# A change to a kernel

A Trainium2 kernel in Tile. Each change is traced through the code before it is run; then its result is given, and at the end why.

## The inputs

From the reference program:

~~~python
D_MODEL = 1024
BATCH = 1
SEQ = 512
DEPTH = 2
PLE_DIM = 256
HEAD_DIM = 64
N_Q_HEADS = 16
N_KV_HEADS = 4
Q_PER_KV = N_Q_HEADS // N_KV_HEADS
WINDOW = 128
BLOCK = 128
ROPE_THETA = 10000.0
ATT_Q = N_Q_HEADS * HEAD_DIM
ATT_KV = N_KV_HEADS * HEAD_DIM
RW_HEADS = 16
RW_HEAD = 64
RW_DIM = RW_HEADS * RW_HEAD
DECAY_RANK = 64
ICLR_RANK = 64
GATE_RANK = 160
RW_SHIFT_COLS = 3 * RW_DIM + DECAY_RANK + ICLR_RANK + GATE_RANK
D_IN = ATT_Q + 2 * ATT_KV + RW_SHIFT_COLS + 2 * D_MODEL
FFN_DIM = 2816
CONV_W = 3
NORM_EPS = 1e-6
GN_EPS = 64e-5
kernel_name = 'hybrid_swa_sink_rwkv7_convffn_ple'
_drawn_inputs = setup_inputs
def setup_inputs(seed: int = 0) -> dict:
    key = jax.random.key(seed)
    ks = iter(jax.random.split(key, 40))
    def nrm(shape, scale):
        return jax.random.normal(next(ks), shape, jnp.float32) * scale
    def gain(n):
        return 1.0 + nrm((DEPTH, n), 0.05)
    L = DEPTH
    return {
        'x': nrm((BATCH, SEQ, D_MODEL), 1.0),
        'p': nrm((DEPTH, BATCH, SEQ, PLE_DIM), 1.0),
        'positions': jnp.broadcast_to(jnp.arange(SEQ, dtype=jnp.int32)[None], (BATCH, SEQ)),
        'norm_mix_pre': gain(D_MODEL),
        'w_in': nrm((L, D_MODEL, D_IN), D_MODEL ** -0.5),
        'att_sinks': nrm((L, N_Q_HEADS), 0.5),
        'w_o_att': nrm((L, ATT_Q, D_MODEL), ATT_Q ** -0.5),
        'rw_mu': jax.random.uniform(next(ks), (L, RW_SHIFT_COLS), jnp.float32),
        'rw_w0': nrm((L, RW_DIM), 0.5),
        'rw_w2': nrm((L, DECAY_RANK, RW_DIM), DECAY_RANK ** -0.5),
        'rw_a0': nrm((L, RW_DIM), 0.5),
        'rw_a2': nrm((L, ICLR_RANK, RW_DIM), ICLR_RANK ** -0.5),
        'rw_g2': nrm((L, GATE_RANK, RW_DIM), GATE_RANK ** -0.5),
        'rw_k_k': 0.85 + nrm((L, RW_DIM), 0.1),
        'rw_k_a': 1.0 + nrm((L, RW_DIM), 0.1),
        'rw_r_k': nrm((L, RW_HEADS, RW_HEAD), 0.1),
        'rw_gn_w': gain(RW_DIM),
        'rw_gn_b': nrm((L, RW_DIM), 0.01),
        'w_o_rw': nrm((L, RW_DIM, D_MODEL), RW_DIM ** -0.5),
        'w_out': nrm((L, D_MODEL, D_MODEL), D_MODEL ** -0.5),
        'norm_mix_post': gain(D_MODEL),
        'norm_ffn_pre': gain(D_MODEL),
        'w_up': nrm((L, D_MODEL, 2 * FFN_DIM), D_MODEL ** -0.5),
        'conv_w': nrm((L, CONV_W, 2 * FFN_DIM), CONV_W ** -0.5),
        'conv_b': nrm((L, 2 * FFN_DIM), 0.01),
        'w_down': nrm((L, FFN_DIM, D_MODEL), FFN_DIM ** -0.5),
        'norm_ffn_post': gain(D_MODEL),
        'w_ple': nrm((L, PLE_DIM, D_MODEL), PLE_DIM ** -0.5),
        'w_ple_gate': nrm((L, D_MODEL, D_MODEL), D_MODEL ** -0.5),
        'norm_ple': gain(D_MODEL),
    }
def setup_inputs(seed=0):
    import zlib
    import numpy as np
    out = dict(_drawn_inputs(seed))
    spreads = {}
    factors = {'att_sinks': 4.558, 'rw_gn_b': 5.219, 'conv_b': 4.903}
    for name, (base, spread) in spreads.items():
        noise = np.random.default_rng([zlib.crc32(name.encode()), seed]).standard_normal(out[name].shape)
        drawn = base * np.exp(spread * noise) if base else spread * noise
        out[name] = __import__('jax').numpy.asarray(drawn.astype(out[name].dtype))
    for name, factor in factors.items():
        out[name] = (out[name] * factor).astype(out[name].dtype)
    return out
~~~

## The kernel

This version passes the check below. Parts that the changes do not touch are left out, as marked.

~~~python
from contextlib import ExitStack
import numpy as np
import concourse.bass as bass
import concourse.tile as tile
from concourse import mybir
from concourse._compat import with_exitstack
from concourse.masks import make_identity
F32 = mybir.dt.float32
F32R = mybir.dt.float32r
I32 = mybir.dt.int32
AF = mybir.ActivationFunctionType
ALU = mybir.AluOpType
AX = mybir.AxisListType
PSUM = bass.MemoryType.PSUM
DRAM = bass.MemoryType.DRAM
P = 128
T = 512
DM = 1024
KT = DM // P
C = 64
NC = T // C
NB = T // P
TH = T // 2
PRIO = 3000
HALVES = (slice(0, TH), slice(TH, T))
FF = 2816
FT = FF // P
NORM_EPS = 1e-6
GN_EPS = 64e-5
DECAY = float(np.exp(-0.5))
NEG = -1e30
RSQRT_SEED = 1597463007.0
V_NAMES = [
# ... lines 34 to 38 left out
V_OFF = {}
# ... lines 40 to 43 left out
NV = _o
class Ctx:
    pass
class Trunk:
    def __init__(self, ctx, tc, a, out, L, dbg):
# ... lines 49 to 51 left out
        self.cls = "x"
        self.pre = {}
        self.lo_eng = nc.vector
        self.const = ctx.enter_context(tc.tile_pool(name="const", bufs=1))
        self.wpool = ctx.enter_context(tc.tile_pool(name="wpool", bufs=1))
        self.small = ctx.enter_context(tc.tile_pool(name="small", bufs=4))
        self.sp = ctx.enter_context(tc.tile_pool(name="spool", bufs=1))
        self.psm = ctx.enter_context(tc.tile_pool(name="psm", bufs=1, space=PSUM))
        self.pst = ctx.enter_context(tc.tile_pool(name="pst", bufs=2, space=PSUM))
        self.pss = ctx.enter_context(tc.tile_pool(name="pss", bufs=3, space=PSUM))
        self.dram = ctx.enter_context(tc.tile_pool(name="dram", bufs=1, space=DRAM))
        const = self.const
        self.ident = const.tile([P, P], F32, name="ident")
        make_identity(nc, self.ident)
        self.ones1 = const.tile([P, 1], F32, name="ones1")
        nc.vector.memset(self.ones1, 1.0)
    def constants(self):
        nc, const, ident = self.nc, self.const, self.ident
        self.blockones = const.tile([P, P], F32, name="blockones")
# ... lines 71 to 73 left out
        self.ind2 = const.tile([P, 2], F32, name="ind2")
# ... lines 75 to 77 left out
        self.smask = const.tile([P, T], F32, name="smask")
        nc.gpsimd.memset(self.smask, 1.0)
        nc.gpsimd.memset(self.smask.rearrange("p (c t) -> p c t", t=C)[:, :, 0:1], 0.0)
        self.amask = const.tile([P, P], F32, name="amask")
# ... lines 82 to 87 left out
        self.ST = [const.tile([P, 2, 2, 64], F32, name=f"ST{i}") for i in range(2)]
        for t_ in self.ST:
            nc.gpsimd.memset(t_, 0.0)
    def att_constants(self, ap):
        nc = self.nc
        self.tmask = ap.tile([P, 2 * P], F32, name="tmask")
        nc.gpsimd.memset(self.tmask, 0.0)
        nc.gpsimd.affine_select(out=self.tmask, in_=self.tmask, pattern=[[-1, 2 * P]], base=P,
                                channel_multiplier=1, compare_op=ALU.is_ge, fill=NEG)
        nc.gpsimd.affine_select(out=self.tmask, in_=self.tmask, pattern=[[1, 2 * P]], base=-1,
                                channel_multiplier=-1, compare_op=ALU.is_ge, fill=NEG)
    def dump(self, name, ap, idx=None):
        if name in self.dbg:
            self.nc.sync.dma_start(self.dbg[name] if idx is None else self.dbg[name][idx], ap)
    def PM(self, cls="m"):
        if cls == "x":
            self.nx = (self.nx + 1) % 3
            cls = "mmf"[self.nx]
        return self.psm.tile([P, T], F32, name="p" + cls, tag="p" + cls, bufs={"m": 2, "f": 1}[cls])
    def PT(self, name="tp"):
        return self.pst.tile([P, T], F32, name=name, tag="tp")
    def PS(self, name="sc"):
        return self.pss.tile([P, T], F32, name=name, tag="sc")
    def dma(self, out, in_):
        return self.nc.sync.dma_start(out=out, in_=in_)
    def act(self, out, in_, func=AF.Copy, **kw):
        return self.nc.scalar.activation(out=out, in_=in_, func=func, **kw)
    def tt(self, out, in0, in1, op):
        return self.nc.vector.tensor_tensor(out=out, in0=in0, in1=in1, op=op)
    def ts(self, out, in0, s1, s2=None, op0=ALU.mult, op1=ALU.add):
        return self.nc.vector.tensor_scalar(out=out, in0=in0, scalar1=s1, scalar2=s2, op0=op0, **({} if s2 is None else {"op1": op1}))
    def stt(self, out, in0, s, in1, op0, op1):
        return self.nc.vector.scalar_tensor_tensor(out=out, in0=in0, scalar=s, in1=in1, op0=op0, op1=op1)
    def load_w(self, src, kn, width=P, cls="m", low=None):
        if cls == "x":
            self.nw = (self.nw + 1) % 2
            cls = "mf"[self.nw]
        nb = {"m": (2, 3, 3), "f": (1, 2, 2)}[cls]
        w = self.wpool.tile([P, kn, width], F32, name="w", tag="w" + cls, bufs=nb[0])
        self.dma(w, src)
        wh = self.wpool.tile([P, kn, width], F32R, name="wh", tag="wh" + cls, bufs=nb[1])
        self.act(wh, w)
        if low is not None:
            for lw in low:
                self.lo_eng.tensor_tensor(out=wh[lw], in0=w[lw], in1=wh[lw].bitcast(F32), op=ALU.subtract)
            kn = low[0][1].start
            if kn == 0:
                return wh, None
            w, wh_ = w[:, :kn], wh
            wh = wh[:, :kn]
        wl = self.wpool.tile([P, kn, width], F32R, name="wl", tag="wl" + cls, bufs=nb[2])
        self.lo_eng.tensor_tensor(out=wl, in0=w, in1=wh.bitcast(F32), op=ALU.subtract)
        return (wh if low is None else wh_), wl
    def raw_w(self, src, width, A):
        res = []
        n, k0 = src.shape[1], 0
        while k0 < n:
            kn = min(4, n - k0)
            w = A("raw").rearrange("p (k x) -> p k x", k=4)[:, :kn, :width]
            self.last_raw = self.dma(w, src[:, k0:k0 + kn, :]).ins
            res.append(w)
            k0 += kn
        return res
    def split_raw(self, raws, A):
        res = []
        for w in raws:
            kn, width = w.shape[1:]
            wh, wl = (A(x, F32R).rearrange("p (k x) -> p k x", k=4)[:, :kn, :width] for x in ("kwh", "kwl"))
            self.act(wh, w)
            self.lo_eng.tensor_tensor(out=wl, in0=w, in1=wh.bitcast(F32), op=ALU.subtract)
            res += [(wh[:, k], wl[:, k]) for k in range(kn)]
        return res
    def load_wk(self, src, width=P):
        res = []
        n = src.shape[1]
        for k0 in range(0, n, 4):
            kn = min(4, n - k0)
            wh, wl = self.load_w(src[:, k0:k0 + kn, :], kn, width, self.cls)
            res += [(wh[:, k], wl[:, k]) for k in range(kn)]
        return res
    def proj_half(self, ps, ws, act, hs):
        n = len(act)
        for k in range(n):
            self.mm3(ps[:, hs], ws[k], tuple(x[:, hs] for x in act[k]), k == 0, k == n - 1)
    def lead(self, jobs, act, A):
        raws = [self.raw_w(src, width, A) for _, src, width in jobs]
        yield
        out = []
        for i, (key, src, width) in enumerate(jobs):
            ps = self.PS("lead") if i < 3 else self.PM("m")
            out.append((key, ps, width, self.split_raw(raws[i], A)))
            self.proj_half(ps[:width], out[-1][3], act, HALVES[0])
        yield
        for key, ps, width, ws in out:
            self.proj_half(ps[:width], ws, act, HALVES[1])
        self.pre = {key: ps for key, ps, _, _ in out}
        yield
    def split(self, src, hi, lo):
        self.act(hi, src)
        self.tt(lo, src, hi.bitcast(F32), ALU.subtract)
        return hi, lo
    def mm3(self, ps, lhs, rhs, start, stop):
        (wh, wl), (ah, al) = lhs, rhs
        mm = self.nc.tensor.matmul
        mm(ps, wh, ah, start=start, stop=False)
        mm(ps, wh, al, start=False, stop=False)
        mm(ps, wl, ah, start=False, stop=stop)
    def proj(self, src, act, width=P, cls=None, key=None):
        if key in self.pre:
            return self.pre.pop(key)
        cls = cls or self.cls
        ps = self.PM(cls)
        n, k0 = len(act), 0
        while k0 < n:
            kn = min(4, n - k0)
            wh, wl = self.load_w(src[:, k0:k0 + kn, :], kn, width, cls)
            for k in range(kn):
                self.mm3(ps[:width], (wh[:, k], wl[:, k]), act[k0 + k], k0 + k == 0, k0 + k == n - 1)
            k0 += kn
        return ps
    def rsqrt(self, v, shape, name):
        y = self.small.tile(shape, F32, name=name + "y")
        self.ts(y.bitcast(I32), v.bitcast(I32), -0.5, RSQRT_SEED)
        t = self.small.tile(shape, F32, name=name + "t")
        for _ in range(3):
            self.tt(t, y, y, ALU.mult)
            self.stt(t, t, -0.5, v, ALU.mult, ALU.mult)
            self.stt(y, t, 1.5, y, ALU.add, ALU.mult)
        return y
    def rstd_half(self, acc, eps, hs):
        nc = self.nc
        ps = self.PT("ssq")
        for b in range(2):
            nc.tensor.matmul(ps[:, b:b + 1], acc[:, hs.start + b * P:hs.start + (b + 1) * P], self.ones1, start=b == 0, stop=b == 1)
        v = self.small.tile([P, 2], F32, name="nv")
        self.ts(v, ps[:, 0:2], 1.0 / DM, eps)
        y = self.rsqrt(v, [P, 2], "nr")
        pb = self.PT("rstd")
        for b in range(2):
            nc.tensor.matmul(pb[:, b * P:(b + 1) * P], y[:, b:b + 1].broadcast_to([P, P]), self.ident, start=True, stop=True)
        return pb[:, 0:TH]
    def addsq(self, acc, src, hs, first, N, eng=None):
        if first:
            return self.act(acc[:, hs], src, AF.Square)
        q = N("sq")
        i = self.act(q[:, hs], src, AF.Square)
        (eng or self.nc.vector).tensor_tensor(out=acc[:, hs], in0=acc[:, hs], in1=q[:, hs], op=ALU.add)
        return i
    def pre_sq(self, xs, N, hs):
        acc = N("acc")
        for k in range(KT):
            i = self.addsq(acc, xs[k][:, hs], hs, k == 0, N)
        self.last_sq = i.ins
        return acc
    def pre_norm(self, xs, acc, g, N, hb, hs):
        rs = self.rstd_half(acc, NORM_EPS, hs)
        for k in range(KT):
            t = N("hn")
            self.stt(t[:, hs], xs[k][:, hs], g[:, k:k + 1], rs, ALU.mult, ALU.mult)
            hi, lo = (x[:, hs] for x in hb[k])
            self.last_hi = self.act(hi, t[:, hs]).ins
            self.tt(lo, t[:, hs], hi.bitcast(F32), ALU.subtract)
    def post_norm(self, ys, acc, g, eps, xs, hs):
        rs = self.rstd_half(acc, eps, hs)
        for k in range(KT):
            self.stt(ys[k][:, hs], ys[k][:, hs], g[:, k:k + 1], rs, ALU.mult, ALU.mult)
            self.nc.gpsimd.tensor_tensor(out=xs[k][:, hs], in0=xs[k][:, hs], in1=ys[k][:, hs], op=ALU.add)
    def dt(self, name, n=DM):
        return self.dram.tile([n, T], F32, name=name)
    @staticmethod
    def row(t, k):
        return t[k * P:(k + 1) * P, :]
    @staticmethod
    def alloc(pool, tag, bufs):
        def f(name, dt=F32):
            return pool.tile([P, T], dt, name=name, tag=tag, bufs=bufs)
        return f
    def load_vec(self, l):
        vec = self.const.tile([P, NV], F32, name="vec", bufs=1)
        self.dma(vec, self.a["vecs"][l])
        def vv(n):
            o, c = V_OFF[n]
            return vec[:, o:o + c]
        self.vv = vv
    def derived(self, n, s1, s2, name):
        t = self.const.tile([P, V_OFF[n][1]], F32, name=name, bufs=1)
        self.ts(t, self.vv(n), s1, s2)
        return t
    def shift(self, ps, n, col, t, parts=P):
        mu = self.vv("mu_" + n)[:parts, col:col + 1]
        self.act(t[:parts], ps[:parts], scale=self.om[n][:parts, col:col + 1])
        self.stt(t[:parts, 1:], ps[:parts, :T - 1], mu, t[:parts, 1:], ALU.mult, ALU.add)
        return t
    def trig(self, N, csd):
        nc = self.nc
        freq = self.const.tile([P, 2], F32, name="freq")
# ... lines 284 to 291 left out
        c3 = float(np.float32(2 * np.pi - c1 - c2))
        for x, (off, add) in enumerate(((0.0, 0.0), (0.25, float(np.pi / 2)))):
            kr, ki, rr = N("kr"), N("ki", I32), N("rr")
            self.ts(kr, ang, float(1 / (2 * np.pi)), off)
            nc.vector.tensor_copy(out=ki, in_=kr)
            nc.vector.tensor_copy(out=kr, in_=ki)
            self.stt(rr, kr, -c1, ang, ALU.mult, ALU.add)
            self.stt(rr, kr, -c2, rr, ALU.mult, ALU.add)
            self.stt(rr, kr, -c3, rr, ALU.mult, ALU.add)
            if add:
                self.ts(rr, rr, add, op0=ALU.add)
            self.ts(rr, rr, 3.1415925, -3.1415925, ALU.min, ALU.max)
            self.act(rr, rr, AF.Sin)
            if x == 0:
                self.ts(rr, rr, freq[:, 1:2])
            self.dma(self.row(csd, x), rr)
    def lora(self, l, N, W):
        a, h = self.a, self.h
        wa = self.shift(self.proj(a["w_wa"][l], h, key="wa"), "wa", 0, N("wa"))
        self.act(wa[0:64], wa[0:64], AF.Tanh)
        self.wa = []
        lo = W("wal", F32R)
        for rows in (slice(0, 64), slice(64, 128)):
            hh = W("wah", F32R)
            for r2 in (slice(0, 64), slice(64, 128)):
                self.act(hh[r2], wa[rows])
            self.tt(lo[rows], wa[rows], hh[rows].bitcast(F32), ALU.subtract)
            self.wa.append((hh, lo[rows], rows))
        sg = []
        for i, parts in enumerate((P, 32)):
            t = self.shift(self.proj(a["w_g1" if i == 0 else "w_g2"][l], h, width=parts, key="g%d" % i), "g", i, N("sg"), parts)[:parts]
            self.act(t, t, AF.Tanh, scale=0.5)
            self.ts(t, t, 1.0, 0.5, ALU.add, ALU.mult)
            if i == 0:
                sg.append(self.split(t, N("sgh", F32R), N("sgl", F32R)))
            else:
                st = N("sgs", F32R)
                self.act(st[0:32], t)
                self.act(st[64:96], t)
                self.tt(st[32:64], t, st[0:32].bitcast(F32), ALU.subtract)
                sg.append(st[0:96])
        self.gd = self.dt(f"gd{l}")
        for j in range(8):
            gw = self.load_w(a["w_g"][l, j], 2, low=((slice(64, 96), slice(1, 2)),))
            gp = self.PM()
            self.mm3(gp, (gw[0][:, 0], gw[1][:, 0]), sg[0], True, False)
# ... lines 338 to 341 left out
    def attention(self, l, ap, N, F):
        nc, a, h, small = self.nc, self.a, self.h, self.small
        Q, V, O = self.alloc(ap, "Q", 10), self.alloc(ap, "V", 2), self.alloc(ap, "O", 8)
        cosT, sinT = (self.alloc(ap, "cs", 2)(n) for n in ("cosT", "sinT"))
        self.dma(sinT, self.row(self.csd, 0))
        self.dma(cosT, self.row(self.csd, 1))
        def rope(ps, early=False):
            q, t = Q("q"), N("qs")
            if early:
                self.act(q, ps)
                ps = q
            for b in range(4):
                self.act(t[b * 32:b * 32 + 32], ps[(b ^ 1) * 32:(b ^ 1) * 32 + 32])
            self.tt(q, ps, cosT, ALU.mult)
            self.tt(t, t, sinT, ALU.mult)
            self.tt(q, q, t, ALU.add)
            return q
        kT = [rope(self.proj(a["w_k_att"][l, j], h, key="k%d" % j), True) for j in range(2)]
        vps = [self.PM() for _ in range(2)]
        for kq in range(4):
            wv = self.load_w(a["w_v_att"][l, :, kq * 2:(kq + 1) * 2, :], 2, 256)
            for tt in range(NB):
                o_ = vps[tt // 2][:, (tt % 2) * 256:(tt % 2 + 1) * 256]
                for k2 in range(2):
                    hh, hl = (x[:, tt * P:(tt + 1) * P] for x in h[kq * 2 + k2])
                    first = kq == 0 and k2 == 0 and tt % 2 == 0
                    last = kq == 3 and k2 == 1 and tt % 2 == 1
                    nc.tensor.matmul(o_, hh, wv[0][:, k2], start=first, stop=False)
                    nc.tensor.matmul(o_, hh, wv[1][:, k2], start=False, stop=False)
                    nc.tensor.matmul(o_, hl, wv[0][:, k2], start=False, stop=last)
        vt = [V("vt").rearrange("p (b x) -> p b x", b=2) for _ in range(2)]
        for i in range(2):
            self.act(vt[i], vps[i].rearrange("p (b x) -> p b x", b=2))
        qT = []
        self.atd = self.dt(f"atd{l}")
        sink = self.vv("sink").rearrange("p (g i) -> p g i", g=2)
        live = []
        for gp in range(2):
            for j in range(4):
                qT.append(rope(self.proj(a["w_q"][l, gp * 4 + j], h)))
                self.dump("qT", qT[-1], gp * 4 + j)
            o = [O("o") for _ in range(4)]
            for n in range(NB):
                live.append(self.attend(gp, n, qT, kT, vt, o, sink[:, gp], N))
                next(live[-1])
                if len(live) > 1:
                    next(live[-2]); next(live[-2])
                    live = live[-1:]
        for it in live:
            for _ in it:
                pass
        self.tad = self.dt(f"tad{l}")
        self.gate(l, "w_ga", F, self.tad)
    def att_out(self, l, F, o_act):
        self.mad = self.dt(f"mad{l}")
        for m in range(KT):
            t = F("ta")
            self.dma(t, self.row(self.tad, m))
            ps = self.proj(self.a["w_oa"][l, m], o_act)
            self.stt(t, t, 1.0, ps, ALU.add, ALU.mult)
            self.dma(self.row(self.mad, m), t)
    def attend(self, gp, n, qT, kT, vt, o, sink, N):
        nc, small = self.nc, self.small
        kb = [n] if n == 0 else [n - 1, n]
        KW = P * len(kb)
        tm = self.tmask[:, P:] if n == 0 else self.tmask
        mx = small.tile([P, 8], F32, name="mx")
        sm = [N("sm") for _ in range(4)]
        for ih in range(2):
            for par in range(2):
                r_ = slice(par * 64, par * 64 + 64)
                sc = self.PT("scores")
                for x in range(2):
                    i = 2 * ih + x
                    scv = sc[:, x * 256:x * 256 + KW]
                    nc.tensor.matmul(scv, qT[gp * 4 + i][r_, n * P:(n + 1) * P], kT[gp][r_, kb[0] * P:(n + 1) * P],
                                     start=True, stop=True)
                for x in range(2):
                    i = 2 * ih + x
                    c_ = 2 * i + par
                    scv = sc[:, x * 256:x * 256 + KW]
                    nc.vector.tensor_tensor_reduce(out=sm[i][:, par * 256:par * 256 + KW], in0=scv, in1=tm, scale=1.0,
                                                   scalar=NEG, op0=ALU.add, op1=ALU.max, accum_out=mx[:, c_:c_ + 1])
        m_, nm, es, den, rec = (small.tile([P, 8], F32, name=x) for x in ("m_", "nm", "es", "den", "rec"))
        self.stt(m_, mx, 0.125, sink, ALU.mult, ALU.max)
        self.ts(nm, m_, -1.0)
        self.tt(es, sink, m_, ALU.subtract)
        yield
        self.act(es, es, AF.Exp)
        vs = [(2 * i + par, sm[i][:, par * 256:par * 256 + KW]) for i in range(4) for par in range(2)]
        for c_, v_ in vs:
            self.act(v_, v_, AF.Exp, scale=0.125, bias=nm[:, c_:c_ + 1], accum_out=den[:, c_:c_ + 1])
        self.tt(den, den, es, ALU.add)
        nc.vector.reciprocal(out=rec, in_=den)
        for c_, v_ in vs:
            self.ts(v_, v_, rec[:, c_:c_ + 1])
        yield
        ov = self.PS("ov")
        for par in range(2):
            pts = []
            for b in range(len(kb)):
                tp = self.PS("pT")
                for i in range(4):
                    nc.tensor.transpose(tp[:, i * P:(i + 1) * P], sm[i][:, par * 256 + b * P:par * 256 + (b + 1) * P], self.ident)
                pt = N("pt")
                self.act(pt, tp)
                pts.append(pt)
            g_ = (2 * gp + par) * 64
            for b in range(len(kb)):
                nc.tensor.matmul(ov[par * 64:par * 64 + 64], vt[kb[b] // 2][:, kb[b] % 2, g_:g_ + 64], pts[b],
                                 start=b == 0, stop=b == len(kb) - 1)
        for i in range(4):
            self.act(o[i][:, n * P:(n + 1) * P], ov[:, i * P:(i + 1) * P])
        if n == NB - 1:
            for i in range(4):
                self.dump("o", o[i], gp * 4 + i)
                self.dma(self.row(self.atd, gp * 4 + i), o[i])
        yield
    def rwkv(self, l, rp):
        self.od = []
        R = Ctx()
        R.T = self.alloc(rp, "T", 7)
        R.U = self.alloc(rp, "U", 3)
        self.scr = rp.tile([64, 2, 256], F32, name="scr")
        R.rp = rp
        self.bvd = self.dt(f"bvd{l}")
        R.yact = []
        for grp in range(4):
            self.rwkv_group(l, grp, R)
        return R
    def rwkv_prep(self, l, j, gi, R, X2, DC, ssp, nd):
        nc, a, h, vv, dv, rp = self.nc, self.a, self.h, self.vv, self.dv, R.rp
        NP_ = 32
# ... lines 475 to 477 left out
        def ch(t):
            return t.rearrange("p (c t) -> p c t", t=C)
# ... lines 480 to 494 left out
        q.AR = rp.tile([P, NC, 2, C], F32, name="AR", tag="AR", bufs=4)
        av, rv = q.AR[:, :, 0, :], q.AR[:, :, 1, :]
        bk = [rp.tile([P, T], F32, name="bk", tag="bk", bufs=4) for _ in range(2)]
        def bkv(x, hf):
            return bk[hf].rearrange("p (c x t) -> p c x t", x=2, t=C)[:, :, x, :]
        sq = Tm("kksq")
        self.act(sq, k, AF.Square, scale=vv("k_k")[:, c1])
# ... lines 502 to 522 left out
        q.AM = [rp.tile([P, NC, P], F32, name="AM", tag="AM", bufs=8) for _ in range(2)]
# ... lines 524 to 536 left out
        for hf in range(2):
# ... lines 538 to 543 left out
            t = rp.tile([P, 4, P], F32, name="bkT", tag="bkT", bufs=6)
# ... lines 545 to 558 left out
    def rwkv_inverse(self, l, grp, R, pairs, ssp, nd):
        nc, rp, small = self.nc, R.rp, self.small
        G, NP_ = 2, 32
        NB_ = 2 * NP_
        zd = self.dram.tile([NB_, 32, 32], F32, name=f"zd{l}_{grp}")
        Z = [rp.tile([P, 2 * NC, 64], F32, name="Z", tag="Z", bufs=4) for _ in range(G)]
# ... lines 565 to 567 left out
        rs = small.tile([P, 32], F32, name="rs", bufs=2)
# ... lines 569 to 578 left out
        tmp = flat[1][:, 512:648]
# ... lines 580 to 609 left out
    def rwkv_group(self, l, grp, R):
        nc, rp, small, vv = self.nc, R.rp, self.small, self.vv
        G = 2
        X2 = rp.tile([P, 4, 2, G, 2, 64], F32, name="X2", tag="X2", bufs=2)
        ssp = small.tile([P, 32], F32, name="ssp", bufs=2)
        DC = small.tile([P, G, NC], F32, name="DC")
        nd = self.dram.tile([64, 32, 32], F32, name=f"nd{l}_{grp}")
        pairs = [self.rwkv_prep(l, grp * G + gi, gi, R, X2, DC, ssp, nd) for gi in range(G)]
        Z = self.rwkv_inverse(l, grp, R, pairs, ssp, nd)
        st = None
        Y = []
        gh = [(gi, hh) for gi in range(G) for hh in range(2)]
        for c in range(NC):
            cp, par = c // 2, c % 2
            if c % 4 == 0:
                Y.append(rp.tile([P, 2, G, 2, 64], F32, name="Y", tag="Y", bufs=3))
            xs = self.PS("xs")
            xv = xs[:, 0:G * P].rearrange("p (g h x) -> p g h x", g=G, h=2)
            if c > 0:
                for gi in range(G):
                    nc.tensor.matmul(xs[:, gi * P:(gi + 1) * P], pairs[gi].AR[:, c].rearrange("p x t -> p (x t)"),
                                     st[:, gi].rearrange("p h x -> p (h x)"), start=gi == 0, stop=False)
            for n, (gi, hh) in enumerate(gh):
                nc.tensor.matmul(xv[0:64, gi, hh], pairs[gi].AM[hh][64:128, c, 0:64], X2[64:128, cp, par, gi, hh],
                                 start=c == 0 and n == 0, stop=n == 3)
            rsb = self.scr[0:64, c % 2]
            nc.vector.tensor_copy(out=rsb, in_=xs[0:64, 0:G * P])
            uh = self.PS("uh")
            for gi, hh in gh:
# ... lines 639 to 641 left out
            if c < NC - 1:
                sp_ = self.PS("sp")
                for gi, hh in gh:
                    nc.tensor.matmul(sp_[hh * 64:hh * 64 + 64, gi * 64:gi * 64 + 64], pairs[gi].bkT[c // 4][:, c % 4, hh * 64:hh * 64 + 64],
                                     X2[:, cp, par, gi, hh], start=True, stop=True)
            for n, (gi, hh) in enumerate(gh):
                nc.tensor.matmul(xv[64:128, gi, hh], pairs[gi].AM[hh][:, c, 64:128], X2[:, cp, par, gi, hh],
                                 start=c == 0 and n == 0, stop=n == 3)
            if c < NC - 1:
                ns = self.ST[c % 2]
                if c > 0:
                    nc.gpsimd.tensor_tensor(out=ns, in0=st, in1=DC[:, :, c:c + 1].rearrange("p g (h o) -> p g h o", o=1).broadcast_to([P, G, 2, 64]), op=ALU.mult)
                for hh in range(2):
                    rows = slice(hh * 64, hh * 64 + 64)
                    src = sp_[rows, 0:G * 64].rearrange("p (g x) -> p g x", g=G)
                    if c > 0:
                        self.tt(ns[rows, :, hh], src, ns[rows, :, hh], ALU.add)
                    else:
                        nc.vector.tensor_copy(out=ns[rows, :, hh], in_=src)
                st = ns
            self.act(Y[c // 4][par * 64:par * 64 + 64, cp % 2].rearrange("p g h x -> p (g h x)"), xs[64:128, 0:G * P])
        for hf in range(2):
            yv = Y[hf].rearrange("p c g h x -> p (c g h) x")
            sm, vr = small.tile([P, 8], F32, name="gsum"), small.tile([P, 8], F32, name="gvar")
            nc.vector.tensor_reduce(out=sm, in_=yv, op=ALU.add, axis=AX.X)
            self.ts(sm, sm, 1.0 / 64)
            def b8(t):
                return t.rearrange("p (c o) -> p c o", o=1).broadcast_to([P, 8, 64])
            self.tt(yv, yv, b8(sm), ALU.subtract)
            sq = rp.tile([P, 8, 64], F32, name="gsq", tag="U", bufs=3)
            self.act(sq, yv, AF.Square)
            nc.vector.tensor_reduce(out=vr, in_=sq, op=ALU.add, axis=AX.X)
            self.ts(vr, vr, 1.0 / 64, GN_EPS)
            self.tt(yv, yv, b8(self.rsqrt(vr, [P, 8], "gr")), ALU.mult)
        for gi in range(G):
            j = grp * G + gi
            c1 = slice(j, j + 1)
            yt = self.PS("yt")
            for cp in range(4):
# ... lines 681 to 683 left out
            self.dma(g, self.row(self.gd, j))
            self.act(o, yt, AF.Identity, scale=vv("gn_w")[:, c1], bias=vv("gn_b")[:, c1])
            self.tt(o, o, bv, ALU.add)
            self.tt(o, o, g, ALU.mult)
            self.dma(self.row(self.yrd, j), o)
    def gate(self, l, name, F, dst, nf=KT):
        for m in range(KT):
            ps = self.proj(self.a[name][l, m], self.h, cls="f" if m < nf else "x")
            t = F("gt")
            self.act(t, ps, AF.Tanh, scale=0.5)
            self.dma(self.row(dst, m), t)
    def run(self):
        nc, tc, a = self.nc, self.tc, self.a
        row = self.row
        H = self.alloc(self.sp, "H", 16)
        F = self.alloc(self.sp, "F", 3)
        self.csd = self.dt("csd", 2 * P)
        x_src = [row(a["xT"], k) for k in range(KT)]
        self.load_vec(0)
        xstack = ExitStack()
        xpool = xstack.enter_context(tc.tile_pool(name="x0", bufs=1))
        N = self.alloc(xpool, "N", 40)
        x0 = xpool.tile([P, KT, T], F32, name="x0")
        for hs in HALVES:
            self.dma(x0[:, :, hs], a["xT"].rearrange("(k p) t -> p k t", p=P)[:, :, hs])
        xs = [x0[:, k] for k in range(KT)]
        tail = lambda hs: None
        for l in range(self.L):
            vv = self.vv
            if l > 0:
                self.load_vec(l)
            hb = self.h = h = [(H("hh", F32R), H("hl", F32R)) for _ in range(KT)]
            jobs = [("wa", a["w_wa"][l], P), ("g0", a["w_g1"][l], P), ("g1", a["w_g2"][l], 32)]
            jobs += [("k%d" % j, a["w_k_att"][l, j], P) for j in range(2)]
            ld = self.lead(jobs, h, N)
            next(ld)
            for hs in HALVES:
                with tc.high_priority(offset=PRIO):
                    tail(hs)
                    self.pre_norm(xs, self.pre_sq(xs, N, hs), self.vv("pre"), N, hb, hs)
                next(ld)
            if l > 0:
                xd = self.dt(f"xd{l}")
                for k in range(KT):
                    self.dma(row(xd, k), xs[k])
                x_src = [row(xd, k) for k in range(KT)]
            for k in range(KT):
                self.dump("h", h[k][0].bitcast(F32), k)
            xstack.close()
            vv = self.vv
            self.om = {n: self.derived("mu_" + n, -1.0, 1.0, "om_" + n) for n in ("r", "k", "v", "wa", "g")}
            self.dv = dict(w0h=self.derived("w0", 0.5, 0.0, "w0h"), a0h=self.derived("a0", 0.5, 0.0, "a0h"),
                           nkk=self.derived("k_k", -1.0, 0.0, "nkk"), hkk=self.derived("k_k", 0.5, 0.0, "hkk"),
                           ka1=self.derived("k_a", 0.5, 0.0, "ka1"), ka2=self.derived("k_a", -0.5, 1.0, "ka2"))
            self.yrd = self.dt(f"yrd{l}")
            self.cls = "m"
            self.lo_eng = nc.gpsimd
            wst = ExitStack()
            WA = self.alloc(wst.enter_context(tc.tile_pool(name=f"wa{l}", bufs=1)), "WA", 3)
            with tc.tile_pool(name=f"att{l}", bufs=1) as ap:
                N = self.alloc(ap, "N", 26)
# ... lines 745 to 753 left out
            rp = rst.enter_context(tc.tile_pool(name=f"rw{l}", bufs=1))
            R = self.rwkv(l, rp)
# ... lines 756 to 758 left out
            for j in range(8):
                t = R.T("o")
                self.dma(t, row(self.atd, j))
                o_act.append(self.split(t, H("oh", F32R), H("ol", F32R)))
            self.cls = "x"
            self.att_out(l, F, o_act)
            yact = []
            tags = ["T"] * 7 + ["bk"] * 4 + ["bkT"] * 5
            bufs = {"T": 7, "bk": 4, "bkT": 6}
            for j in range(8):
                t = F("yr")
                self.dma(t, row(self.yrd, j))
                hi, lo = (rp.tile([P, T], F32R, name="yr", tag=tags[2 * j + x], bufs=bufs[tags[2 * j + x]]) for x in range(2))
                yact.append(self.split(t, hi, lo))
                self.dump("yrw", hi.bitcast(F32), j)
            self.cls = "x"
            self.lo_eng = nc.vector
            mixed = []
            for m in range(KT):
                ps = self.proj(a["w_or"][l, m], yact)
                tb, mt = F("tb"), F("mt")
                self.dma(tb, row(self.tbd, m))
                self.dma(mt, row(self.mad, m))
                self.stt(tb, tb, 1.0, ps, ALU.add, ALU.mult)
                self.tt(tb, tb, mt, ALU.add)
                mixed.append(self.split(tb, H("mh", F32R), H("ml", F32R)))
            rst.close()
            wst.close()
            xstack = ExitStack()
            fp = xstack.enter_context(tc.tile_pool(name=f"ff{l}", bufs=1))
            N = self.alloc(fp, "G", 64)
            def lin(src, act, As, evac):
                n = KT - len(As)
                acc = N("acc")
                ys = [N("yo") for _ in range(KT)]
                self.res = ys, acc
                def done(m, ps, hs):
                    sq = evac(ys[m][:, hs], ps[:, hs], m, hs)
                    self.addsq(acc, sq, hs, m == 0, N)
                for m in range(n):
                    done(m, self.proj(src(m), act), slice(0, T))
                raws = [A and self.raw_w(src(n + i), P, A) for i, A in enumerate(As)]
                yield
                ws = [A and self.split_raw(raws[i], A) for i, A in enumerate(As)]
                for hs in HALVES:
                    for i in range(len(As)):
                        ps = self.PM("x") if i < 3 or hs is HALVES[0] else self.PS("half")
                        self.proj_half(ps, ws[i] or self.load_wk(src(n + i)), act, hs)
                        done(n + i, ps, hs)
                    if hs is HALVES[0]:
                        yield
                yield
            def copy(y, ps, m, hs):
                self.act(y, ps)
                return ps
            ed = self.dt(f"ed{l}")
            pa = []
            for k in range(2):
                t = F("p")
                self.dma(t, a["pT"][l, k * P:(k + 1) * P, :])
                pa.append(self.split(t, N("ph", F32R), N("pl", F32R)))
            wo = lin(lambda m: a["w_out"][l, m], mixed, [N] * 4, copy)
            next(wo)
            xs = []
            for k in range(KT):
                t = N("x")
                self.dma(t, x_src[k])
                xs.append(t)
            hb = h = [(N("hh", F32R), N("hl", F32R)) for _ in range(KT)]
            ld = self.lead([(m, a["w_up"][l, m], P) for m in (0, FT, 1, FT + 1, 2)], h, N)
            next(ld)
            next(wo)
            self.lo_eng = nc.gpsimd
            for hs in HALVES:
                with tc.high_priority(offset=PRIO):
                    self.post_norm(*self.res, vv("post"), 4 * NORM_EPS, xs, hs)
                    acc = self.pre_sq(xs, N, hs)
                if hs is HALVES[0]:
                    with tc.issue_after(self.last_sq):
                        next(wo)
                with tc.high_priority(offset=PRIO):
                    self.pre_norm(xs, acc, vv("fpre"), N, hb, hs)
                next(ld)
            for m in range(KT):
                ps = self.proj(a["w_ple"][l, m], pa, cls="f")
                t = F("e")
                self.act(t, ps)
                self.dma(row(ed, m), t)
            self.lo_eng = nc.vector
            for k in range(KT):
                self.dump("x1", xs[k], k)
            xm = self.dt(f"xm{l}")
            for k in range(KT):
                self.dma(row(xm, k), xs[k])
            with tc.issue_after(self.last_hi):
                u = self.ffn(l, h, N)
            xs = []
            for k in range(KT):
                t = N("x")
                x_dma = self.dma(t, row(xm, k)).ins
                xs.append(t)
            for _ in lin(lambda m: a["w_dn"][l, m], u, [None], copy):
                pass
            dn = self.res
            xa = [(N("xh", F32R), N("xl", F32R)) for _ in range(KT)]
            def ple(y, ps, m, hs):
                tg = N("tg")
                self.dma(y, row(ed, m)[:, hs])
                self.act(tg[:, hs], ps, AF.Tanh, scale=0.5)
                self.stt(y, tg[:, hs], 1.0, y, ALU.add, ALU.mult)
                return y
            pg = lin(lambda m: a["w_pg"][l, m], xa, [H] * 4 + [N] * 4, ple)
            with tc.issue_after(x_dma):
                next(pg)
            for hs in HALVES:
                with tc.high_priority(offset=PRIO):
                    self.post_norm(*dn, vv("fpost"), NORM_EPS, xs, hs)
                    for k in range(KT):
                        hi, lo = (x[:, hs] for x in xa[k])
                        self.act(hi, xs[k][:, hs])
                        self.tt(lo, xs[k][:, hs], hi.bitcast(F32), ALU.subtract)
                next(pg)
            ys, acc = self.res
            for k in range(KT):
                self.dump("x2", xs[k], k)
            gp = self.const.tile([P, KT], F32, name="gple", bufs=1)
            nc.gpsimd.tensor_copy(out=gp, in_=vv("ple"))
            def tail(hs, ys=ys, acc=acc, gp=gp, xs=xs):
                self.post_norm(ys, acc, gp, 4 * NORM_EPS, xs, hs)
        for hs in HALVES:
            tail(hs)
            for k in range(KT):
                self.dma(row(self.out, k)[:, hs], xs[k][:, hs])
        xstack.close()
    def ffn(self, l, h, N):
        a, vv = self.a, self.vv
        def conv(m):
            ps = self.proj(a["w_up"][l, m], h, key=m)
            t = N("cv")
            self.act(t, ps, AF.Identity, scale=vv("cw2")[:, m:m + 1], bias=vv("cb")[:, m:m + 1])
            self.stt(t[:, 1:], ps[:, :T - 1], vv("cw1")[:, m:m + 1], t[:, 1:], ALU.mult, ALU.add)
            self.stt(t[:, 2:], ps[:, :T - 2], vv("cw0")[:, m:m + 1], t[:, 2:], ALU.mult, ALU.add)
            return t
        u = []
        for m in range(FT):
            ua = conv(m)
            ub = conv(FT + m)
            self.act(ua, ua, AF.Gelu_apprx_tanh)
            self.tt(ua, ua, ub, ALU.mult)
            u.append(self.split(ua, N("uh", F32R), N("ul", F32R)))
        return u
@with_exitstack
def trunk(ctx, tc, a, out, L=2, dbg=None):
    Trunk(ctx, tc, a, out, L, dbg).run()
IN_NAMES = ["xT", "pT", "positions", "freq", "vecs", "w_wa", "w_g1", "w_g2", "w_wa2", "w_g", "w_k_att", "w_v_att", "w_q",
            "w_ga", "w_gb", "w_oa", "w_or", "w_k", "w_r", "w_v", "w_out", "w_up", "w_dn", "w_ple", "w_pg"]
def layout(inp):
    i = {k: np.asarray(v) for k, v in inp.items()}
    L = i["w_in"].shape[0]
    def tiles(w, width=P):
        l_, k_, n_ = w.shape
        r = w.reshape(l_, k_ // P, P, n_ // width, width).transpose(0, 3, 2, 1, 4)
        return np.ascontiguousarray(r)
    def cols(v):
        return v.reshape(L, -1, P).transpose(0, 2, 1)
    d = {}
    d["xT"] = np.ascontiguousarray(i["x"][0].T)
    d["pT"] = np.ascontiguousarray(i["p"][:, 0].transpose(0, 2, 1))
    d["positions"] = np.ascontiguousarray(i["positions"][0])
# ... lines 928 to 930 left out
    d["freq"] = np.ascontiguousarray(np.stack([np.tile(f, 4), np.tile(sg, 2)], 1))
# ... lines 932 to 934 left out
    heads = np.array([(2 * gp + par) * 4 + h for gp in range(2) for h in range(4) for par in range(2)])
    perm = (heads[:, None] * 64 + np.arange(64)[None]).reshape(-1)
    d["w_q"] = tiles(q[:, :, perm])
    d["w_k_att"] = tiles(k)
    d["w_v_att"] = np.ascontiguousarray(v.reshape(L, KT, P, 256).transpose(0, 2, 1, 3))
    d["w_r"], d["w_k"], d["w_v"] = tiles(rr), tiles(rk), tiles(rv)
    d["w_wa"] = tiles(np.concatenate([wd, ad], -1))[:, 0]
# ... lines 942 to 968 left out
def kernel(**inputs):
# ... lines 970 to 974 left out
    for name in IN_NAMES:
        arr = np.ascontiguousarray(d[name])
        arrays[f"in_{name}_dram"] = arr
        aps[name] = nc.dram_tensor(f"in_{name}_dram", arr.shape, mybir.dt.from_np(arr.dtype), kind="ExternalInput").ap()
    out = nc.dram_tensor("out_0_dram", (DM, T), F32, kind="ExternalOutput").ap()
# ... lines 980 to 984 left out
~~~

## The check

Each version is built for the chip and then run in the instruction-level simulator with its race detector on. The run must end, and the outputs must be finite and agree with the reference within bounds. A version can fail by a data race, a semaphore race, a deadlock, NaN or inf, wrong values, a read of memory that it has not written, or a refusal by the build. The simulator fills memory that was never written with NaN and refuses most reads of bytes that still belong to an earlier tile. Tile gives a tile its slot at its first write; tiles of one tag take their slots in the order in which the code first writes them, while other ready work may be reordered; a deadlock over slots is found when the kernel is built. The race detector takes semaphore waits and drains, with what follows from them, as order. Queue order serves between TensorE's matmuls and transposes, except in the row-tile case below; on another engine it does not order a compute instruction's write after an earlier compute instruction's read, whatever the distance. It also counts as data races, when nothing orders them, two engines on one PSUM bank and 32-partition quadrant, reads included; two matmuls from different row tiles of one tiling mode into one bank and quadrant; and two Pool instructions in which different Q7 cores both read or both write the same 16 partitions, the cores being counted from each operand's start partition. A wait on an engine's compute instruction covers its earlier compute instructions. Most reads of SBUF or PSUM bytes last written under another tensor's name are refused, padding included.

## Change 1, to the kernel above

~~~diff
--- before.py
+++ after.py
@@ -171,11 +171,12 @@
             self.mm3(ps[:, hs], ws[k], tuple(x[:, hs] for x in act[k]), k == 0, k == n - 1)
     def lead(self, jobs, act, A):
         raws = [self.raw_w(src, width, A) for _, src, width in jobs]
+        ws = [self.split_raw(r, A) for r in raws]
         yield
         out = []
         for i, (key, src, width) in enumerate(jobs):
             ps = self.PS("lead") if i < 3 else self.PM("m")
-            out.append((key, ps, width, self.split_raw(raws[i], A)))
+            out.append((key, ps, width, ws[i]))
             self.proj_half(ps[:width], out[-1][3], act, HALVES[0])
         yield
         for key, ps, width, ws in out:
@@ -786,20 +787,25 @@
             wst.close()
             xstack = ExitStack()
             fp = xstack.enter_context(tc.tile_pool(name=f"ff{l}", bufs=1))
-            N = self.alloc(fp, "G", 64)
-            def lin(src, act, As, evac):
+            N, Cn = self.alloc(fp, "G", 56), self.alloc(fp, "C", 8)
+            def lin(src, act, As, evac, tmp):
                 n = KT - len(As)
                 acc = N("acc")
                 ys = [N("yo") for _ in range(KT)]
                 self.res = ys, acc
                 def done(m, ps, hs):
                     sq = evac(ys[m][:, hs], ps[:, hs], m, hs)
-                    self.addsq(acc, sq, hs, m == 0, N)
-                for m in range(n):
-                    done(m, self.proj(src(m), act), slice(0, T))
-                raws = [A and self.raw_w(src(n + i), P, A) for i, A in enumerate(As)]
+                    self.addsq(acc, sq, hs, m == 0, tmp)
+                ws = None
+                for m in range(n + 1):
+                    if m == min(n, 1):
+                        raws = [A and self.raw_w(src(n + i), P, A) for i, A in enumerate(As)]
+                    if n and m == 2:
+                        ws = [A and self.split_raw(raws[i], A) for i, A in enumerate(As)]
+                    if m < n:
+                        done(m, self.proj(src(m), act), slice(0, T))
                 yield
-                ws = [A and self.split_raw(raws[i], A) for i, A in enumerate(As)]
+                ws = ws or [A and self.split_raw(raws[i], A) for i, A in enumerate(As)]
                 for hs in HALVES:
                     for i in range(len(As)):
                         ps = self.PM("x") if i < 3 or hs is HALVES[0] else self.PS("half")
@@ -817,7 +823,7 @@
                 t = F("p")
                 self.dma(t, a["pT"][l, k * P:(k + 1) * P, :])
                 pa.append(self.split(t, N("ph", F32R), N("pl", F32R)))
-            wo = lin(lambda m: a["w_out"][l, m], mixed, [N] * 4, copy)
+            wo = lin(lambda m: a["w_out"][l, m], mixed, [N] * 4, copy, Cn)
             next(wo)
             xs = []
             for k in range(KT):
@@ -832,12 +838,12 @@
             for hs in HALVES:
                 with tc.high_priority(offset=PRIO):
                     self.post_norm(*self.res, vv("post"), 4 * NORM_EPS, xs, hs)
-                    acc = self.pre_sq(xs, N, hs)
+                    acc = self.pre_sq(xs, Cn, hs)
                 if hs is HALVES[0]:
                     with tc.issue_after(self.last_sq):
                         next(wo)
                 with tc.high_priority(offset=PRIO):
-                    self.pre_norm(xs, acc, vv("fpre"), N, hb, hs)
+                    self.pre_norm(xs, acc, vv("fpre"), Cn, hb, hs)
                 next(ld)
             for m in range(KT):
                 ps = self.proj(a["w_ple"][l, m], pa, cls="f")
@@ -854,10 +860,10 @@
                 u = self.ffn(l, h, N)
             xs = []
             for k in range(KT):
-                t = N("x")
+                t = Cn("x")
                 x_dma = self.dma(t, row(xm, k)).ins
                 xs.append(t)
-            for _ in lin(lambda m: a["w_dn"][l, m], u, [None], copy):
+            for _ in lin(lambda m: a["w_dn"][l, m], u, [None], copy, N):
                 pass
             dn = self.res
             xa = [(N("xh", F32R), N("xl", F32R)) for _ in range(KT)]
@@ -867,7 +873,7 @@
                 self.act(tg[:, hs], ps, AF.Tanh, scale=0.5)
                 self.stt(y, tg[:, hs], 1.0, y, ALU.add, ALU.mult)
                 return y
-            pg = lin(lambda m: a["w_pg"][l, m], xa, [H] * 4 + [N] * 4, ple)
+            pg = lin(lambda m: a["w_pg"][l, m], xa, [H] * 4 + [N] * 4, ple, N)
             with tc.issue_after(x_dma):
                 next(pg)
             for hs in HALVES:
~~~

### Trace

1. The hunks, in order.
   - `lead`: `split_raw` for all five jobs moves ahead of the first `yield`, so the split tiles of tag "N" (layer 0) or "G" are first written earlier.
   - `run`: tag "G" goes from 64 to 56 slots, and a new tag "C" gets 8 slots in the same pool. `lin` gains `tmp`; its square tiles come from `tmp`, and `raw_w`/`split_raw` move into the `m` loop.
   - `wo` takes `tmp=Cn`.
   - `pre_sq` and `pre_norm` take `Cn` for "acc", "sq" and "hn".
   - The reloaded `x` tiles move to `Cn`; the `w_dn` `lin` takes `N`.
   - `pg` takes `N`.

2. Space. Every tile is [P,512] F32, 2 KiB per partition. 56 + 8 equals the old 64, so the `ff` pool does not grow. The new operands are the same SBUF tiles on the same engines; only the slot accounting changes.

3. `lead` at layer 0, tag "N", 40 slots. Raws: five jobs of two = 10. Splits: two per raw = 20, held until the second-half projections. Each raw is freed by its split, leaving 20 slots for `acc`, `sq` and `hn`, which are short-lived. The names line up: `out.append((key, ps, width, ws[i]))` uses the list before the later loop `for key, ps, width, ws in out` rebinds `ws`. Closed.

4. The `lin` loop for `wo`: As = [N]*4, n = 4. m=0 projects. m=1 equals min(4,1), so 8 raws are loaded. m=2 splits them into 16 tiles. m=4 does nothing. For `w_dn`: n = 7, As = [None], `raws=[None]`, and `ws` becomes [None] at m=2; a one-element list is truthy, and `ws[i] or self.load_wk(...)` still loads. For `pg`: n = 0, so m=0 equals min(0,1) and the raws are loaded; `ws` stays None and is built after the `yield`. Each list exists before its read.

5. Does tag "C" with 8 slots jam? Order of first writes: `wo` squares (3, then 4), half-0 acc, 7 squares, 4 `wo` squares, 8 hn, then half 1 likewise, then 8 `x`. A square is freed by its add, an hn by its `hi` and `lo`, and acc by the `ssq` matmuls. At most one acc is held beside transients. The `x` tiles fill all 8 slots at the end, and nothing in that layer asks for "C" afterwards. Closed.

6. Tag "G" in the `wo` phase. Held before the half-0 evacuations: pa 4, ys0–3 and acc 5, `wo` splits 16, x 8, lead splits 20: 53. ys4, ys5 and ys6 bring it to 56, so ys7 finds no slot. Is that a deadlock? Half-1 matmuls of `wo` need only `ws`, `mixed` and a PSUM slot. `issue_after(self.last_sq)` ties only instructions on the Scalar queue, so PE may run ahead. Half-0 i=1's bank is evacuated into ys5, and half-1 i=0 takes it, by the rotation "mmf" with 2 + 1 slots. That finishes `ws[0]` and frees 4 tiles, so ys7 proceeds.

7. The `h` tiles next: pa 4 + ys 8 + acc 1 + x 8 + lead 20 = 41, and 16 for `h` makes 57, one too many. The last `lo` waits, but all 8 hn can be written. The second-half `post_norm` then needs no G tile: it uses `PT`, `small`, and existing ys and xs. It frees the ys tiles, so this also resolves. Both places depend on reordering, and neither closes a cycle.

8. Now `ffn` with `N` = tag "G". `u = self.ffn(l, h, N)` reads `h`, 16 G tiles, in every `self.proj(a["w_up"][l, m], h, key=m)`, through the last, `conv(FT + 21)`. So 16 slots stay held until then. Each m leaves two permanent tiles, `N("uh", F32R), N("ul", F32R)`, which `w_dn` needs later.
   - m=0: 16 + ua + ub, then ub is freed by the multiply, and uh, ul are taken: peak 19 of these tiles (h, ua, uh, ul).
   - m=10: 16 + 20 + 3 = 39.
   - m=18: 16 + 36 + 3 = 55, fits.
   - m=19: h 16 + 38 = 54; ua and ub make 56. The multiply frees ub, and uh takes that slot: 56. `ul` is the 57th: `split` writes `lo` from `src` and `hi`, so ua and uh are both still live.
   With 64 slots the maximum, m=21, was 16 + 42 + 3 = 61, which fitted.

9. Can something free a slot at m=19, as in steps 6 and 7? The best case is that pa, x, ys, acc and the lead splits are all gone already; the count above includes none of them. The holders are then h, 38 u tiles, ua and uh.
   - The u tiles are read by `w_dn`, which sums over all 44 of them, including the unwritten ones.
   - ua is freed only after `lo` is written.
   - uh is a u tile.
   - An h tile needs the remaining four projections: ua and ub of m=20 and of m=21. Their outputs go to `PM("x")`, 3 slots in all (2 "pm", 1 "pf"). PE can run three ahead. The fourth needs a bank evacuated, and the evacuation's first instruction, `self.act(t, ps, AF.Identity, ...)`, writes a `cv` tile, a first write in tag "G" that comes behind `ul` and has no slot.
   The `self.pre` entries are keys 0, 22, 1, 23, 2, long popped by m=19. So `ul` waits for h, h for the fourth projection, that for a bank, the bank for a `cv` slot, and `cv` for `ul`: a cycle.

10. Could "C" relieve it? No. `ffn` receives only `N`, and the 8 C slots serve `Cn("x")`. Taking the reloaded `x` out of "G" saves nothing here, because those tiles come after `ffn` in the code anyway.

11. The rest, briefly. The `tail` closure uses xs again in the next layer, so they stay in "C" until their last reads there, and the stores to `xd` precede the next layer's `xstack.close()`. `pg` at m=0 needs, among others, ys, acc, xa 16, 16 splits and tg; u has been freed by then.

12. Forecast. The tight spots of steps 6 and 7 resolve by reordering, but the `ffn` cycle holds on every schedule: 57 G tiles are needed where 56 exist. It does not depend on unseen lines. Slots are assigned when the kernel is built, so a deadlock found there is expected before any value is computed.

Verdict before the run: it deadlocks (chance of passing: 4 in 100).

### Result

The version deadlocked.

~~~text
DeadlockException: Deadlock detected!
Tile vec_11670 (needed by I-11671, InstDMACopy from kernel.py::112) is waiting for a slot of tag 'vec' (without tag= or offset=, a tile's tag is its name) of pool 'const' (bufs=1); all of that tag's slots are held by vec_86.
Tile kwl_11073 (needed by I-11075, InstTensorTensor from kernel.py::157) is waiting for a slot of tag 'H' of pool 'spool' (bufs=16); all of that tag's slots are held by kwh_11044, kwh_11048, kwh_11052, kwh_11056, kwh_11060, kwh_11064, kwh_11068, kwh_11072, kwl_11045, kwl_11049, kwl_11053, kwl_11057, kwl_11061, kwl_11065, kwl_11069, raw_10974.
Tile ul_9770 (needed by I-9772, InstTensorTensor from kernel.py::116) is waiting for a slot of tag 'G' of pool 'ff0' (bufs=56); all of that tag's slots are held by cv_9722, hh_7286, hh_7288, hh_7290, hh_7292, hh_7294, hh_7296, hh_7298, hh_7300, hl_7287, hl_7289, hl_7291, hl_7293, hl_7295, hl_7297, hl_7299, hl_7301, uh_8208, uh_8222, uh_8273, uh_8361, uh_8449, uh_8537, uh_8625, uh_8713, uh_8801, uh_8889, uh_8977, uh_9065, uh_9153, uh_9241, uh_9329, uh_9417, uh_9505, uh_9593, uh_9681, uh_9769, ul_8209, ul_8223, ul_8274, ul_8362, ul_8450, ul_8538, ul_8626, ul_8714, ul_8802, ul_8890, ul_8978, ul_9 [cut]
Tile w_10047 (needed by I-10048, InstDMACopy from kernel.py::112) is waiting for a slot of tag 'wf' of pool 'wpool' (bufs=1); all of that tag's slots are held by w_10011.
Tile pm_9902 (needed by I-9909, InstMatmult from kernel.py::193) is waiting for a slot of tag 'pm' (without tag= or offset=, a tile's tag is its name) of pool 'psm' (bufs=2); all of that tag's slots are held by pm_9773, pm_9814.
Tile wh_10067 (needed by I-10068, InstActivation from kernel.py::114) is waiting for a slot of tag 'whm' of pool 'wpool' (bufs=3); all of that tag's slots are held by wh_10031, wh_9923, wh_9995.
Tile wh_10013 (needed by I-10014, InstActivation from kernel.py::114) is waiting for a slot of tag 'whf' of pool 'wpool' (bufs=2); all of that tag's slots are held by wh_9905, wh_9977.
[cut]
~~~

## Trying a fix

Steps 8 and 9 found it: `ul_9770` is the 57th G tile, with `cv_9722`, `uh_9769` and sixteen h tiles among the holders (list cut). The repair must supply 61 G slots within 64; three suffice for C's transients once `x` returns to G and `w_dn`'s squares use C.

~~~diff
--- before.py
+++ after.py
@@ -788,5 +788,5 @@
             xstack = ExitStack()
             fp = xstack.enter_context(tc.tile_pool(name=f"ff{l}", bufs=1))
-            N, Cn = self.alloc(fp, "G", 56), self.alloc(fp, "C", 8)
+            N, Cn = self.alloc(fp, "G", 61), self.alloc(fp, "C", 3)
             def lin(src, act, As, evac, tmp):
                 n = KT - len(As)
@@ -861,8 +861,8 @@
             xs = []
             for k in range(KT):
-                t = Cn("x")
+                t = N("x")
                 x_dma = self.dma(t, row(xm, k)).ins
                 xs.append(t)
-            for _ in lin(lambda m: a["w_dn"][l, m], u, [None], copy, N):
+            for _ in lin(lambda m: a["w_dn"][l, m], u, [None], copy, Cn):
                 pass
             dn = self.res
~~~

At m=21, `ffn` needs h 16, earlier u tiles 42, ua, uh and ul: 61. `w_dn` needs u 44, x 8, acc 1 and ys 8: again 61, with its squares in C. `pg` peaks near 60. C holds one acc and two rotating transients, each freed by its own reader. The pool stays at 64 tiles. The risk is a cycle through the narrow C, or one in `pg` or the next layer's lead that the first deadlock hid. Chance of passing: 82 in 100.

The patched version passed the check.

The run confirms that both layers build and pass the check; the patched version was not run on a chip. The patch cures the fault. It gives up five of the eight C slots and C's hold on the reloaded `x`. "The repair must supply 61 G slots" overstates `ffn`: its last projection has read `h` before `ub` is written, so 59 suffice there; `w_dn`'s peak is 61 in code order, and its half-1 matmuls may run before the last `yo` tile is written. Returning all 64 slots to G is another repair, untested.

## Why change 1 failed

The rule is the one stated under the check: a tile takes its slot at its first write, and tiles of one tag are first written in code order, so a peak above the tag's slots deadlocks when nothing ahead of the waiting tile can be freed. Before the change, `ffn` drew on 64 slots of "G", and its peak while `h` is held is 59, first at m=20 (16 + 40 + 3). The slots given to "C" were out of its reach.

The vec and 'H' entries are likely downstream: kwl_11073 is a 17th tile on 16 slots, but `pg` has the same `[H] * 4` in the first kernel, which passes, and in the patched version, which passes too.

On a chip. The build stops while the instructions are being ordered, so no program exists and nothing reaches a chip.

The trace in hindsight. The forecast was right: step 8 decided it at m=19 and step 9 closed the cycle. One slip is in step 8: `h` is read "in every" projection. Keys 0, 22, 1, 23 and 2 return early from `self.pre`, so 39 of the 44 calls read it there, as step 9 half says; the count at m=19 is untouched. Step 8's 61 at m=21 is too high: the last projection has read `h` before `ub` is written, so `h` is free when `uh` and `ul` of m=21 are written. Step 2 is wrong that the engines stay the same: the splits of the `w_up` `lead` now come before `self.lo_eng = nc.gpsimd`, so their subtractions move from Pool to Vector; the slot counts do not change. Step 5's "half 1 likewise" is loose, since half 1 has no `wo` squares. Step 11 left out tag "H" in `pg`, where 16 split tiles and a raw make 17. The tight places of steps 6 and 7 did not stop layer 0: the 'G' entry printed is `ul`. No deciding step rested on left-out lines.

To carry over. When a change moves slots from one tag to another, recount the peak of each remaining user of the first tag over all its trips, including tiles kept across trips, and not just the users that moved.
